# A change to a kernel

A Trainium2 kernel in Tile. Each change is traced through the code before it is run; then its result is given, and at the end why.

## The inputs

From the reference program:

~~~python
D_MODEL = 1024
BATCH = 1
SEQ = 1024
DEPTH = 1
HEAD_DIM = 64
A_HEADS = 8
A_KV_HEADS = 2
A_GROUP = A_HEADS // A_KV_HEADS
B_HEADS = 8
A_Q_W = A_HEADS * HEAD_DIM
A_KV_W = A_KV_HEADS * HEAD_DIM
B_W = B_HEADS * HEAD_DIM
MIX_W = A_Q_W + B_W
D_IN = A_Q_W + 2 * A_KV_W + 3 * B_W
WINDOW = 128
BLK = 128
ROPE_THETA = 500000.0
ROT_DIM = HEAD_DIM // 4
GRID_W = 64
NA_KH = 8
NA_KW = 16
D_FF = 2816
CONV_W = 3
EPS = 1e-6
kernel_name = "hybrid_window_gqa_neighbourhood_convffn"
_drawn_inputs = setup_inputs
def setup_inputs(seed: int = 0) -> dict:
    key = jax.random.key(seed)
    ks = jax.random.split(key, 16)
    f32 = jnp.float32
    nrm = lambda k, shape, s: jax.random.normal(k, shape, f32) * s
    return {
        "x": jax.random.normal(ks[0], (BATCH, SEQ, D_MODEL), f32),
        "norm_mix": 1.0 + nrm(ks[1], (DEPTH, D_MODEL), 0.02),
        "w_in": nrm(ks[2], (DEPTH, D_MODEL, D_IN), D_MODEL ** -0.5),
        "sink": nrm(ks[3], (DEPTH, A_HEADS), 0.5),
        "rpb": nrm(ks[4], (DEPTH, B_HEADS, 2 * NA_KH - 1, 2 * NA_KW - 1), 0.1),
        "norm_a": 1.0 + nrm(ks[5], (DEPTH, A_Q_W), 0.02),
        "norm_b": 1.0 + nrm(ks[6], (DEPTH, B_W), 0.02),
        "w_out": nrm(ks[7], (DEPTH, MIX_W, D_MODEL), MIX_W ** -0.5),
        "norm_ffn": 1.0 + nrm(ks[8], (DEPTH, D_MODEL), 0.02),
        "w_gate": nrm(ks[9], (DEPTH, D_MODEL, D_FF), D_MODEL ** -0.5),
        "w_up": nrm(ks[10], (DEPTH, D_MODEL, D_FF), D_MODEL ** -0.5),
        "conv_w": nrm(ks[11], (DEPTH, CONV_W, D_FF), CONV_W ** -0.5),
        "conv_b": nrm(ks[12], (DEPTH, D_FF), 0.02),
        "w_down": nrm(ks[13], (DEPTH, D_FF, D_MODEL), D_FF ** -0.5),
        "norm_final": 1.0 + nrm(ks[14], (D_MODEL,), 0.02),
    }
def setup_inputs(seed=0):
    import zlib
    import numpy as np
    out = dict(_drawn_inputs(seed))
    spreads = {}
    factors = {'sink': 8.0,
     'norm_a': 5.099,
     'norm_b': 5.049,
     'norm_ffn': 5.244,
     'conv_b': 7.326,
     'norm_final': 2.87}
    for name, (base, spread) in spreads.items():
        noise = np.random.default_rng([zlib.crc32(name.encode()), seed]).standard_normal(out[name].shape)
        drawn = base * np.exp(spread * noise) if base else spread * noise
        out[name] = __import__('jax').numpy.asarray(drawn.astype(out[name].dtype))
    for name, factor in factors.items():
        out[name] = (out[name] * factor).astype(out[name].dtype)
    return out
~~~

## The kernel

This version passes the check below. Parts that the changes do not touch are left out, as marked.

~~~python
from contextlib import ExitStack
import concourse.bass as bass
import concourse.tile as tile
from concourse import mybir
F32 = mybir.dt.float32
F32R = mybir.dt.float32r
AF = mybir.ActivationFunctionType
ALU = mybir.AluOpType
PSUM = bass.MemoryType.PSUM
D, S, HD = 1024, 1024, 64
KT = D // 128
NB = S // 128
HALF = 512
ROT = 16
DFF = 2816
FT = DFF // 128
GROUP = 4
EPS = 1e-6
MASKED = 1e30
LAG, LATE = 3, 13
FILL0, FILL1 = 22, 12
RATES = [43, 50, 21, 21, 21, 21, 13, 19, 20, 17]
SPARE = (3, 6)
AHEAD = 2
EVA = (1, 3, 5, 8)
WARM = 8
REST = 11
ROWS, GW, KH, KW = 16, 64, 8, 16
RPB_W = 2 * KW - 1
RPB_LEN = RPB_W * (2 * ROWS - 1)
RAW_LEN = RPB_W * (ROWS - 1) + 24
C_NMIX, C_NFFN, C_NFIN, C_NA, C_NB, C_CW, C_CB, C_SINK = 0, 8, 16, 24, 28, 32, 98, 120
C_END = 128
K_ID, K_MA, K_MB, K_SCALE, K_END = 0, 128, 512, 1152, 1153
def hybrid_layer(tc, xT, w_in, w_out, w_gate, w_up, w_down, small, sink, rpb, consts, rope, out):
    nc = tc.nc
    with ExitStack() as ctx:
        pool = lambda name, bufs, **kw: ctx.enter_context(tc.tile_pool(name=name, bufs=bufs, **kw))
        cpool = pool("const", 1)
        lpool = pool("long", 1)
        psum = pool("psum", 2, space=PSUM)
        attention_pools = ctx.enter_context(ExitStack())
        inner = lambda name, bufs: attention_pools.enter_context(tc.tile_pool(name=name, bufs=bufs))
        wpool = inner("weights", 3)
        tpool = inner("temps", 3)
        apool = inner("att", 2)
        spool = inner("stats", 6)
        slots = {"xg": 16, "op": 14, "mix": 8, "rstd": 1}
        def big(name, tag, dt=F32):
            return lpool.tile([128, S], dt, name=name, tag=tag, bufs=slots[tag])
        def tmp(name, dt=F32, n=S):
            return tpool.tile([128, n], dt, name=name, tag="t", padded_shape=[128, S + 2])
        def bank(name, tag):
            return psum.tile([128, HALF], F32, name=name, tag=tag)
        f32 = lambda ap: ap.bitcast(F32)
        tsl = lambda h: slice(h * HALF, (h + 1) * HALF)
        col = lambda c: par[:, c:c + 1]
        par = cpool.tile([128, C_END], F32, name="par")
        nc.scalar.dma_start(par[:, 0:C_SINK], small)
        ones = cpool.tile([128, 128], F32, name="ones")
        nc.gpsimd.memset(ones, 1.0 / D)
        eps = cpool.tile([128, 1], F32, name="eps")
        nc.gpsimd.memset(eps, EPS)
        cst = cpool.tile([128, K_END], F32, name="cst")
        ident = cst[:, K_ID:K_ID + 128]
        def load_x(k, parts=1):
            xt = big("xt", "op")
            n = S // parts
            for i in range(parts):
                nc.sync.dma_start(xt[:, i * n:(i + 1) * n], xT[k, :, i * n:(i + 1) * n])
            return xt
        head = [[wpool.tile([128, 4, 128], dt, name="w0", tag=tag, bufs=n) for dt, tag, n in ((F32, "raw", 2), (F32R, "whi", 3), (F32R, "wlo", 3))] for _ in range(2)]
# ... lines 73 to 75 left out
        xts = [load_x(0, 2), load_x(1, 2)]
        ctx.enter_context(tc.manual_schedule(engines={mybir.EngineType.PE}))
        warm = cpool.tile([128, 1], F32, name="warm")
        nc.scalar.activation(warm, eps, AF.Square)
        warm_ps = psum.tile([128, HALF], F32, name="warm_ps", tag="pt")
        for _ in range(WARM):
            nc.tensor.matmul(warm_ps[:, 0:128], ones, ones, start=True, stop=True)
        def fetch_w(src):
            raw = wpool.tile([128, 4, 128], F32, name="raw", tag="raw", bufs=2)
            nc.sync.dma_start(raw, src)
            return raw
        def halve_w(raw):
            hi, lo = (wpool.tile([128, 4, 128], F32R, name=n, tag=n) for n in ("whi", "wlo"))
            nc.scalar.activation(hi, raw, AF.Copy)
            nc.vector.tensor_tensor(lo, raw, f32(hi[:, :, :]), op=ALU.subtract)
            return [(hi[:, j, :], lo[:, j, :]) for j in range(4)]
        def load_w(src):
            return halve_w(fetch_w(src))
        def block(ps, w, x, h, first, last):
            nc.tensor.matmul(ps, w[0], x[0][:, tsl(h)], start=first, stop=False)
            nc.tensor.matmul(ps, w[0], x[1][:, tsl(h)], start=False, stop=False)
            nc.tensor.matmul(ps, w[1], x[0][:, tsl(h)], start=False, stop=last)
        def product(ps, ws, xs, h):
            for i, (w, x) in enumerate(zip(ws, xs, strict=True)):
                block(ps, w, x, h, i == 0, i == len(ws) - 1)
                yield
        def split_scaled(src, scale, name, tag):
            hi, lo = big(name + "h", tag, F32R), big(name + "l", tag, F32R)
            nc.scalar.activation(hi, src, AF.Copy, scale=scale)
            nc.vector.scalar_tensor_tensor(lo, src, scale, f32(hi[:, :]), op0=ALU.mult, op1=ALU.subtract)
            return hi, lo
        def split(src, name, tag):
            hi, lo = big(name + "h", tag, F32R), big(name + "l", tag, F32R)
            nc.scalar.activation(hi, src, AF.Copy)
            nc.vector.tensor_tensor(lo, src, f32(hi[:, :]), op=ALU.subtract)
            return hi, lo
        def squares(tiles, engine):
            acc = None
            for t in tiles:
                s2 = tmp("sq")
                nc.scalar.activation(s2, t, AF.Square)
                if acc is not None:
                    engine.tensor_tensor(s2, s2, acc, op=ALU.add)
                acc = s2
            return acc
        def inverse_narrow(sqs, dim, tag, n=4):
            ps = bank("ss", tag)
            for i, sq in enumerate(sqs):
                for c in range(n):
                    nc.tensor.matmul(ps[:, c:c + 1], sq[:, c * 128:(c + 1) * 128], ones[:, 0:1], start=c == 0 and i == 0,
                                     stop=i == len(sqs) - 1, skip_group_check=True)
            v = cpool.tile([128, 4], F32, name="v4", tag="v4", bufs=4)
            nc.scalar.activation(v[:, 0:n], ps[:, 0:n], AF.Sqrt, bias=eps, scale=float(D) / dim)
            nc.vector.reciprocal(v[:, 0:n], v[:, 0:n])
            return v
        def widen(v, tag, n=4):
            wide = bank("sw", tag)
            for c in range(n):
                nc.tensor.matmul(wide[:, c * 128:(c + 1) * 128], v[:, c:c + 1].to_broadcast([128, 128]), ident,
                                 start=c == 0, stop=True, skip_group_check=True)
            return wide
        def evacuate(t, ps, h, grid):
            if not grid:
                nc.vector.tensor_tensor(t[:, tsl(h)], ps, rstd1[:, tsl(h)], op=ALU.mult)
            else:
                v = lambda ap: ap.rearrange("p (r b c) -> p r b c", b=NB, c=8)
                o = t[:, :].rearrange("p (b r c) -> p r b c", r=ROWS, c=8)[:, 8 * h:8 * h + 8]
                nc.vector.tensor_tensor(o, v(ps[:, :]), v(rstd1[:, tsl(h)]), op=ALU.mult)
        folded = []
        def rotate(t, n):
            m = slice(0, n)
            f, u = folded[0]
            folded.append(folded.pop(0))
            rows = lambda s: t[4 * s:n:8].rearrange("a (c w) -> a c w", w=128)
            fold = lambda s: f[m, s]
            for s in range(2):
                (nc.scalar, nc.sync)[s].dma_start(fold(s), rows(s))
            for s in range(2):
                nc.vector.tensor_tensor(u[m, s], f[m, 1 - s], rs[m, s], op=ALU.mult)
            nc.vector.tensor_tensor(f[m], f[m], rc[m], op=ALU.mult)
            nc.vector.tensor_tensor(f[m], f[m], u[m], op=ALU.add)
            for s in range(2):
                nc.sync.dma_start(rows(s), fold(s))
        def split_pair(t):
            a, b = big("q", "op", F32R), big("q", "op", F32R)
            nc.scalar.activation(a, t, AF.Copy, scale=-HD ** -0.5)
            lo = t[:, :].bitcast(F32R)
            nc.vector.scalar_tensor_tensor(lo, t, -HD ** -0.5, f32(a[:, :]), op0=ALU.mult, op1=ALU.subtract)
            nc.sync.dma_start(f32(b[0:64, :]), f32(a[64:128, :]))
            nc.sync.dma_start(f32(b[64:128, :]), t[64:128])
            nc.sync.dma_start(f32(a[64:128, :]), t[0:64])
            return [a, b]
        def split_first(t):
            a, b = big("q", "op", F32R), big("q", "op", F32R)
            for x, hi, lo in ((a, slice(0, 64), slice(64, 128)), (b, slice(64, 128), slice(0, 64))):
                nc.scalar.activation(x[hi], t[hi], AF.Copy, scale=-HD ** -0.5)
                nc.vector.scalar_tensor_tensor(x[lo], t[hi], -HD ** -0.5, f32(x[hi, :]), op0=ALU.mult, op1=ALU.subtract)
            return [a, b]
        def split_first_k(t):
            a, b = big("ka", "op", F32R), big("kb", "op", F32R)
            up, down = slice(0, 64), slice(64, 128)
            nc.scalar.activation(a[up], t[up], AF.Copy)
            nc.vector.tensor_tensor(b[up], t[up], f32(a[up, :]), op=ALU.subtract)
            nc.vector.tensor_tensor(a[down], t[up], f32(a[up, :]), op=ALU.subtract)
            nc.scalar.activation(b[down], t[up], AF.Copy)
            return a, b
        def split_qk(t):
            a, b, q = big("ka", "op", F32R), big("kb", "op", F32R), big("q", "op", F32R)
            by = cst[:, K_SCALE:K_SCALE + 1]
            nc.scalar.activation(a, t, AF.Copy, scale=by)
            nc.vector.scalar_tensor_tensor(b, t, by, f32(a[:, :]), op0=ALU.mult, op1=ALU.subtract)
            nc.sync.dma_start(f32(q[0:64, :]), f32(a[0:64, :]))
            nc.sync.dma_start(f32(q[64:128, :]), f32(b[0:64, :]))
            nc.sync.dma_start(f32(a[0:64, :]), f32(b[64:128, :]))
            nc.sync.dma_start(f32(b[0:64, :]), f32(a[64:128, :]))
            return q, (a, b)
        def split_k(t, e):
            a, b = big("ka", "op", F32R), big("kb", "op", F32R)
            o = 64 - e
            nc.scalar.activation(a[e:e + 64], t[e:e + 64], AF.Copy)
            nc.sync.dma_start(f32(b[o:o + 64, :]), f32(a[e:e + 64, :]))
            nc.vector.tensor_tensor(b[e:e + 64], t[e:e + 64], f32(a[e:e + 64, :]), op=ALU.subtract)
            nc.sync.dma_start(f32(a[o:o + 64, :]), f32(b[e:e + 64, :]))
            return a, b
        def split_v(t, halves):
            v = [big("v", "op", F32R) for _ in halves]
            for g in range(2):
                ps = bank("vt", "pt")
                for c in range(4):
                    nc.tensor.transpose(ps[:, c * 128:(c + 1) * 128], t[:, (4 * g + c) * 128:(4 * g + c + 1) * 128], ident)
                for i, e in enumerate(halves):
                    src = ps[:, :].rearrange("p (c w) -> p c w", w=128)[:, :, e * 64:e * 64 + 64]
                    dst = v[i][:, :].rearrange("p (c w) -> p c w", w=128)[:, 4 * g:4 * g + 4]
                    nc.scalar.activation(dst[:, :, 0:64], src, AF.Copy)
                    nc.vector.tensor_tensor(dst[:, :, 64:128], src, f32(dst[:, :, 0:64]), op=ALU.subtract)
            return [x[:, :].rearrange("p (c w) -> p c w", w=128) for x in v]
        qa, ka, va, qb, kb, vb = {}, {}, {}, {}, {}, {}
        mix = [None] * 8
        def post(m, t):
            if m < 6:
                g, i = divmod(m, 3)
                if i == 0:
                    va[g] = split_v(t, (1,))[0]
                    rotate(t, 64)
                    ka[g] = split_k(t, 0) if g else split_first_k(t)
                else:
                    rotate(t, 128)
                    qa[g, i - 1] = split_pair(t) if g else split_first(t)
            else:
                hp, i = divmod(m - 6, 3)
                if i == 0:
                    vb[2 * hp], vb[2 * hp + 1] = split_v(t, (0, 1))
                else:
                    h = 2 * hp + i - 1
                    qb[h], kb[h] = split_qk(t)
        def near(b):
            return [c for c in (b - 1, b, b + 1) if 0 <= c < NB]
        def scores(q, k, b):
            cs = near(b)
            n = 128 * len(cs)
            ps = bank("s", "s")
            qs = q[:, b * 128:(b + 1) * 128]
            for i in range(2):
                nc.tensor.matmul(ps[:, 0:n], qs, k[i][:, cs[0] * 128:cs[0] * 128 + n], start=i == 0, stop=i == 1)
            return ps, n
        pairs = [0]
        def pair_tile(spare=False):
            pairs[0] += 1
            if spare and pairs[0] % 7 in SPARE:
                return lpool.tile([128, 2, 386], F32, name="p", tag="mix", bufs=slots["mix"], padded_shape=[128, 2, 512])
            return apool.tile([128, 2, 386], F32, name="p", tag="p", bufs=5)
        def softmax(st, j, ps, n, bias, nsink=None):
            w = lambda ap: ap.rearrange("p (c w) -> p c w", w=128)
            p = st["p"]
            with tc.high_priority(offset=50):
                nm = spool.tile([128, 1], F32, name="nm")
                if j == 0:
                    st["sm"], st["n"] = spool.tile([128, 2], F32, name="sm"), [n, n]
# ... lines 254 to 256 left out
                nc.vector.tensor_tensor_reduce(
                    out=w(p[:, j, 0:n]), in0=w(ps[:, 0:n]), in1=bias, scale=1.0, scalar=3e38 if nsink is None else nsink[:, j:j + 1],
                    op0=ALU.add, op1=ALU.min, accum_out=nm)
                e = n if nsink is None else n + 1
                nc.scalar.activation(p[:, j, 0:e], p[:, j, 0:e], AF.Exp, bias=nm, scale=-1.0, accum_out=sm[:, j:j + 1])
                if j == 1:
                    nc.vector.reciprocal(sm, sm)
                    for i, m in enumerate(st["n"]):
                        nc.gpsimd.tensor_scalar(p[:, i, 0:m], p[:, i, 0:m], sm[:, i:i + 1], 1.0, op0=ALU.mult, op1=ALU.mult)
        def split_pt(ps, n):
            ph = apool.tile([128, HALF], F32R, name="ph", tag="ph")
            pl = apool.tile([128, HALF], F32R, name="pl", tag="pl")
            nc.scalar.activation(ph[:, 0:n], ps[:, 0:n], AF.Copy)
            nc.vector.tensor_tensor(pl[:, 0:n], ps[:, 0:n], f32(ph[:, 0:n]), op=ALU.subtract)
            return ph, pl
        def unit_window(g, b):
# ... lines 273 to 277 left out
            def q_step(j):
                def go():
                    if j % 2 == 0:
                        st["p"] = pair_tile(True)
                    ps, _ = scores(qa[g, j // 2][j % 2], ka[g], b)
                    softmax(st, j % 2, ps, n, mask, nsink[:, 4 * g + j - j % 2:4 * g + j - j % 2 + 2])
                    ps4[j] = st["p"][:, j % 2, :]
                return go
            def t_step(i):
                def go():
# ... lines 288 to 293 left out
                    def v_step():
                        o, v = st["o"], va[g]
                        nc.tensor.matmul(o, v[:, cs[i], :], ph, start=i == 0, stop=False)
                        nc.tensor.matmul(o, v[:, cs[i], :], pl, start=False, stop=i == len(cs) - 1)
                        if i == len(cs) - 1:
                            leave()
                    return v_step
                return go
            def leave():
                ot = apool.tile([128, 2, 128], F32, name="ot", tag="ot", bufs=1, padded_shape=[128, 4, 128])
                o4 = st["o"][:, :].rearrange("p (j w) -> p j w", w=128)
                for e in range(2):
                    me, other = slice(64 * e, 64 * e + 64), slice(64 - 64 * e, 128 - 64 * e)
                    nc.scalar.activation(ot[me], o4[other, e::2, :], AF.Copy)
                    for i in range(2):
                        if mix[2 * g + i] is None:
                            mix[2 * g + i] = big("mixa", "mix")
                        nc.vector.tensor_tensor(mix[2 * g + i][me, b * 128:(b + 1) * 128], o4[me, e + 2 * i, :], ot[me, i, :], op=ALU.add)
            return [q_step(j) for j in range(4)], [t_step(i) for i in range(len(cs))]
        def bias_tiles(h):
            raw = apool.tile([128, RAW_LEN], F32, name="rr", tag="rr", bufs=1)
            src = bass.AP(tensor=rpb.tensor, offset=rpb.offset + h * RPB_LEN, ap=[[RPB_W, ROWS], [1, 8], [1, RAW_LEN]])
            nc.sync.dma_start(raw, src)
            x = apool.tile([128, 5, 128], F32, name="xb", tag="xb")
            a = raw[:, 0:1]
            view = lambda d0, step, n: bass.AP(
                tensor=a.tensor, offset=a.offset + RAW_LEN - 1 - 8 * (d0 + 1),
                ap=[list(a.ap[0]), [-8 * step, n], [-RPB_W, ROWS], [-1, 8]])
            mk = cst[:, K_MB:K_MB + 640].rearrange("p (v r c) -> p v r c", r=ROWS, c=8)
# ... lines 323 to 327 left out
        def units_grid(h):
# ... lines 329 to 332 left out
            def q_step(b):
                def go():
                    if b == 0:
                        bias_of[h] = bias_of.pop(h, None) or bias_tiles(h)
                    if b == 4 and h < 7:
                        bias_of[h + 1] = bias_tiles(h + 1)
                    x = bias_of[h]
                    if b % 2 == 0:
                        st["p"] = pair_tile()
                    sel = slice(2, 5, 2) if b == 0 else slice(0, 3, 2) if b == NB - 1 else slice(1, 4)
                    ps, n = scores(qb[h], kb[h], b)
                    softmax(st, b % 2, ps, n, x[:, sel, :])
                    ps4[b] = st["p"][:, b % 2, :]
                return go
            def t_step(c):
                def go():
# ... lines 349 to 356 left out
                    def v_step():
                        for half in range(2):
# ... lines 359 to 361 left out
                            lo, hi = (inb[0] - bs[0]) * 128, (inb[-1] - bs[0] + 1) * 128
                            dst = st["o"][half][:, (inb[0] % 4) * 128:(inb[-1] % 4 + 1) * 128]
                            final = c == (4 if half == 0 else NB - 1)
                            nc.tensor.matmul(dst, vb[h][:, c, :], ph[:, lo:hi], start=not st["begun"][half], stop=False, skip_group_check=True)
                            nc.tensor.matmul(dst, vb[h][:, c, :], pl[:, lo:hi], start=False, stop=final, skip_group_check=True)
                            st["begun"][half] = True
                            if final:
# ... lines 369 to 371 left out
            def leave(half):
                i = 4 + h // 2
                if mix[i] is None:
                    mix[i] = big("mixb", "mix")
                ot = apool.tile([128, HALF], F32, name="ot", tag="ot", bufs=1)
                w = lambda ap: ap.rearrange("p (b r c) -> p b r c", r=ROWS, c=8)
                o = st["o"][half]
                nc.scalar.activation(ot[me], o[other], AF.Copy)
                dst = mix[i][me, :].rearrange("p (r b c) -> p b r c", b=NB, c=8)[:, 4 * half:4 * half + 4]
                nc.vector.tensor_tensor(dst, w(o[me, :]), w(ot[me, :]), op=ALU.add)
            chunks = [[0], [1, 2], [3, 4], [5, 6, 7]]
            return [([q_step(2 * i), q_step(2 * i + 1)], [t_step(c) for c in chunks[i]]) for i in range(4)]
        done = set()
        mg, h1, norm = [None] * 8, [None] * KT, {}
        class Project:
            def __init__(self, m):
                self.m, self.grid = m, m >= 6
            def load(self):
                raw, self.raw = (fetch_w(w_in[self.m, :, k:k + 4, :]) for k in (0, 4))
                self.w = halve_w(raw)
            def load_rest(self):
                self.w += halve_w(self.raw)
            def run(self):
                self.t = tmp("t")
                if self.m < 17:
                    for h in range(2):
                        ps = bank("pj", "pj")
                        yield from product(ps, self.w, xg, h)
                        with tc.high_priority(offset=500):
                            evacuate(self.t, ps, h, self.grid)
                else:
                    ps = [bank("pj", "pj") for _ in range(2)]
                    for k in range(KT):
                        for h in range(2):
                            block(ps[h], self.w[k], xg[k], h, k == 0, k == KT - 1)
                            yield
                        if k % 2:
                            mg[k // 2] = split(mix[k // 2], "mg", "xg")
                    for h in range(2):
                        evacuate(self.t, ps[h], h, self.grid)
            def post(self):
                post(self.m, self.t)
                done.add(self.m)
        class OutA:
            def __init__(self, d):
                self.d = d
            def load(self):
                self.w = load_w(w_out[self.d, :, 0:4, :])
            def load_rest(self):
                pass
            def run(self):
                d = self.d
                h1[d] = big("h1", "mix" if d < 4 else "op")
                xt = tmp("xr")
                nc.sync.dma_start(xt, xT[d])
                for h in range(2):
                    ps = bank("pj", "pj")
                    yield from product(ps, self.w, mg[0:4], h)
                    with tc.high_priority(offset=500):
                        nc.vector.tensor_tensor(h1[d][:, tsl(h)], ps, xt[:, tsl(h)], op=ALU.add)
            def post(self):
                pass
        xg, first = [None] * KT, [Project(0), Project(1)]
        def split_x(k, h):
            g = col(C_NMIX + k)
            hi, lo = (t[:, tsl(h)] for t in xg[k])
            nc.scalar.activation(hi, xts[k][:, tsl(h)], AF.Copy, scale=g)
            nc.vector.scalar_tensor_tensor(lo, xts[k][:, tsl(h)], g, f32(hi), op0=ALU.mult, op1=ALU.subtract)
        def first_w(ks):
            for raw, hi, lo in head:
                nc.scalar.activation(hi[:, ks], raw[:, ks], AF.Copy)
                nc.vector.tensor_tensor(lo[:, ks], raw[:, ks], f32(hi[:, ks]), op=ALU.subtract)
        for k in range(2):
# ... lines 445 to 449 left out
        for h in range(2):
            split_x(1, h)
        for p, (_, hi, lo) in zip(first, head):
            p.w = [(hi[:, j, :], lo[:, j, :]) for j in range(4)]
        for k in range(2, 4):
            xts.append(load_x(k))
        for p in first:
            p.w += load_w(w_in[p.m, :, 4:8, :])
        for k in range(4, KT):
# ... lines 459 to 461 left out
        nsink = cpool.tile([128, 8], F32, name="nsink")
        nc.vector.tensor_scalar(nsink, par[:, C_SINK:C_END], -1.0, None, op0=ALU.mult)
        quarters = lambda t: t[:, :].rearrange("p (a s w) -> p a s w", a=4, s=2)
        turns = quarters(big("turns", "mix"))
        rc, rs = turns[:, 0], turns[:, 1]
        nc.sync.dma_start(turns[:, 0:2], rope)
        t = quarters(big("f", "mix"))
        folded += [(t[:, 0], t[:, 1]), (t[:, 2], t[:, 3]), (turns[:, 2], turns[:, 3])]
        banks = [[bank("pj", "pj") for _ in range(2)], [bank("o", "o") for _ in range(2)]]
        acc = None
        for k in range(KT):
            if k > 1:
                xg[k] = split_scaled(xts[k], col(C_NMIX + k), "xg", "xg")
            for h in range(2):
                for p, ps in zip(first, banks):
                    block(ps[h], p.w[k], xg[k], h, k == 0, k == KT - 1)
        acc = squares(xts, nc.vector)
        jobs = [Project(m) for m in range(2, 18)] + [OutA(d) for d in range(KT)]
        third = jobs[0]
        raw, hi, lo = big("raw3", "mix"), big("whi3", "mix", F32R), big("wlo3", "mix", F32R)
        nc.sync.dma_start(raw, w_in[third.m].rearrange("p k c -> p (k c)"))
        nc.scalar.activation(hi, raw, AF.Copy)
        nc.vector.tensor_tensor(lo, raw, f32(hi[:, :]), op=ALU.subtract)
        third.w = [(hi[:, 128 * k:128 * k + 128], lo[:, 128 * k:128 * k + 128]) for k in range(KT)]
        third.t = tmp("t")
        ps3 = [bank("s", "s") for _ in range(2)]
        for _ in product(ps3[0], third.w, xg, 0):
            pass
        rstd1 = big("rstd1", "rstd")
        vs1 = [inverse_narrow([acc[:, tsl(h)]], D, "pt") for h in range(2)]
        rest3 = product(ps3[1], third.w, xg, 1)
        for _ in range(3):
            next(rest3)
        for h in range(2):
            nc.scalar.activation(rstd1[:, tsl(h)], widen(vs1[h], "pt"), AF.Copy)
        for p, ps in zip(first, banks):
            p.t = tmp("t")
            for h in range(2):
                evacuate(p.t, ps[h], h, False)
            if p is first[0]:
                jobs[1].load()
                jobs[1].load_rest()
        for _ in rest3:
            pass
        for p in first:
            with tc.high_priority(offset=400):
                p.post()
        for h in range(2):
            evacuate(third.t, ps3[h], h, False)
        live = {"op": 0}
        needs = lambda m: 2 if m < 6 and m % 3 else 2 if m >= 6 and m % 3 == 0 else 3
        waiting = [third]
        def settle(age):
            while waiting and (len(waiting) > 1 or age >= (LATE if waiting[0].m == 3 else LAG)):
                m = waiting[0].m
                if live["op"] + needs(m) > slots["op"]:
                    break
                live["op"] += needs(m)
                with tc.high_priority(offset=400 if m == 2 else 0):
                    waiting.pop(0).post()
        aux = {}
        def rest():
            for i, job in enumerate(jobs[1:]):
                if i + 2 < len(jobs):
                    jobs[i + 2].load()
                for n, _ in enumerate(job.run()):
                    yield True
                    if n == REST and i + 2 < len(jobs):
                        jobs[i + 2].load_rest()
                    settle(n)
                    if (i, n) in aux:
                        aux[i, n]()
                if isinstance(job, Project):
                    waiting.append(job)
                while len(waiting) > 2:
                    settle(0)
                    if len(waiting) > 2:
                        yield False
        def square_a():
            norm["sq"] = squares(mix[0:4], nc.vector)
        def narrow_a():
            norm["v"] = [inverse_narrow([norm["sq"][:, tsl(h)]], 512, "pt") for h in range(2)]
        def wide_a():
            live["op"] += 1
            norm["a"] = big("rstda", "op")
            for h in range(2):
                nc.scalar.activation(norm["a"][:, tsl(h)], widen(norm["v"][h], "pt"), AF.Copy)
        def normed_a(i):
            return lambda: nc.vector.scalar_tensor_tensor(
                mix[i], mix[i], col(C_NA + i), norm["a"], op0=ALU.mult, op1=ALU.mult)
        aux[11, 8], aux[12, 6], aux[12, 12] = square_a, narrow_a, wide_a
        for i in range(4):
            aux[13, 3 * i + 3] = normed_a(i)
        filler = rest()
        live["op"] = sum(needs(m) for m in (0, 1))
        def fill(n):
            while n > 0 and next(filler, False):
                n -= 1
        units = []
        for g in range(2):
            for b in range(NB):
                q, t = unit_window(g, b)
                units.append((q, t, [3 * g, 3 * g + 1, 3 * g + 2] if b == 0 else [], 0, 1))
        for h in range(8):
            for i, (q, t) in enumerate(units_grid(h)):
                units.append((q, t, [6 + 3 * (h // 2), 7 + h + h // 2] if i == 0 else [], 1, 2))
        fill(FILL0)
        rates = RATES
        flat = []
        for u, (q, t, need, kind, ahead) in enumerate(units):
            flat.append((q, t, need, kind))
        debt = 0.0
        def start(u):
            return [(flat[u][2], s) for s in flat[u][0]]
        order = []
        queue_q = [(u, s) for u in range(len(flat)) for s in flat[u][0]]
        qpos = 0
        def q_until(u, limit):
            nonlocal qpos
            res = []
            while qpos < len(queue_q) and queue_q[qpos][0] <= u and len(res) < limit:
                res.append(queue_q[qpos])
                qpos += 1
            return res
        def run_q(items):
            for u, s in items:
                while any(m not in done for m in flat[u][2]):
                    assert next(filler)
                s()
        sums = {}
        def square_b(u):
            if u == 40:
                sums["b"] = big("sqb", "op")
                nc.scalar.activation(sums["b"], mix[4], AF.Square)
            s2 = tmp("sq")
            nc.scalar.activation(s2, mix[5 if u == 40 else 6], AF.Square)
            nc.vector.tensor_tensor(sums["b"], sums["b"], s2, op=ALU.add)
        pend = None
        run_q(q_until(1, 4 + AHEAD))
        fill(FILL1)
        for u in range(len(flat)):
# ... lines 603 to 616 left out
            for what, e in events:
# ... lines 618 to 627 left out
                debt -= int(debt)
            live["op"] -= 7 if u in (7, 15) else 4 if u >= 16 and u % 4 == 3 else 0
        fill(2)
        pend()
        last = tmp("sq")
        with tc.high_priority(offset=500):
            for h in range(2):
                nc.scalar.activation(last[:, tsl(h)], mix[7][:, tsl(h)], AF.Square)
                nc.vector.tensor_tensor(last[:, tsl(h)], last[:, tsl(h)], sums["b"][:, tsl(h)], op=ALU.add)
        def load_wo(d, pools):
            raw = pools.tile([128, 4, 128], F32, name="raw", tag="raw", bufs=2 if pools is wpool else 3, padded_shape=[128, 4 if pools is wpool else 8, 128])
            nc.sync.dma_start(raw, w_out[d, :, 4:8, :])
            t = big("wo", "op", F32R)[:, :].rearrange("p (s j c) -> p s j c", s=2, c=128)
            nc.scalar.activation(t[:, 0], raw, AF.Copy)
            nc.vector.tensor_tensor(t[:, 1], raw, f32(t[:, 0]), op=ALU.subtract)
            return [(t[:, 0, j, :], t[:, 1, j, :]) for j in range(4)]
        fill(5)
        with tc.high_priority(offset=500):
            vb2 = [inverse_narrow([last[:, tsl(h)]], 512, "pt") for h in range(2)]
        fill(4)
        mg[4:8] = [(big("mgh", "xg", F32R), big("mgl", "xg", F32R)) for _ in range(4)]
        for h in range(2):
            wide = widen(vb2[h], "pt")
            for i in range(4):
                x = mix[4 + i][:, tsl(h)]
                hi, lo = (t[:, tsl(h)] for t in mg[4 + i])
                nc.vector.scalar_tensor_tensor(x, x, col(C_NB + i), wide, op0=ALU.mult, op1=ALU.mult)
                nc.scalar.activation(hi, x, AF.Copy)
                nc.vector.tensor_tensor(lo, x, f32(hi), op=ALU.subtract)
            if h == 0:
# ... lines 658 to 664 left out
        spilled = [dram.tile([128, S], F32, name="h1d", tag=f"h1d{d}") for d in range(KT)]
        half = lambda name: fpool.tile([128, HALF], F32, name=name, tag="tt", bufs=6)
        def split_w(src, n):
            pad = [128, 4, 128]
            hi = fpool.tile([128, n, 128], F32R, name="whi", tag="wh", bufs=9, padded_shape=pad)
            lo = fpool.tile([128, n, 128], F32R, name="wlo", tag="wl", bufs=9, padded_shape=pad)
            nc.scalar.activation(hi, src, AF.Copy)
            nc.vector.tensor_tensor(lo, src, f32(hi[:, :, :]), op=ALU.subtract)
            return [(hi[:, j, :], lo[:, j, :]) for j in range(n)]
        def load_raw(src, n):
            raw = fpool.tile([128, n, 128], F32, name="raw", tag="raw", bufs=3, padded_shape=[128, KT, 128])
            nc.sync.dma_start(raw, src)
            return raw
        def group(ps, ws, xs, first, last):
            for i, (w, x) in enumerate(zip(ws, xs, strict=True)):
                nc.tensor.matmul(ps, w[0], x[0], start=first and i == 0, stop=False, skip_group_check=True)
                nc.tensor.matmul(ps, w[0], x[1], start=False, stop=False, skip_group_check=True)
                nc.tensor.matmul(ps, w[1], x[0], start=False, stop=last and i == len(ws) - 1, skip_group_check=True)
        def operand(src, tag):
            t = big("hg", tag, F32R)
            nc.scalar.activation(t[:, 0:HALF], src, AF.Copy)
            nc.vector.tensor_tensor(t[:, HALF:S], src, f32(t[:, 0:HALF]), op=ALU.subtract)
            return t[:, 0:HALF], t[:, HALF:S]
        K1, K2 = range(0, 4), range(4, 8)
        B, W = {}, {}
        late, total = [], [None, None]
        at = lambda k, h: h1[k][:, tsl(h)]
        def settle_out():
            d, h, ps = late.pop(0)
            nc.vector.tensor_tensor(at(d, h), ps, at(d, h), op=ALU.add)
            nc.scalar.dma_start(spilled[d][:, tsl(h)], at(d, h))
            s2 = half("s2")
            nc.scalar.activation(s2, at(d, h), AF.Square)
            if total[h] is not None:
                nc.vector.tensor_tensor(s2, s2, total[h], op=ALU.add)
            total[h] = s2
        def normed(h, wide, ds):
            for d in ds:
                nc.vector.scalar_tensor_tensor(at(d, h), at(d, h), col(C_NFFN + d), wide, op0=ALU.mult, op1=ALU.mult)
        def pure(f):
            raw = load_raw(w_gate[f], KT)
            W[f, "11"], W[f, "12"] = split_w(raw[:, 0:4], 4), split_w(raw[:, 4:8], 4)
        HEAD = 4
        FH = FT // 2
        FO = [f for k in range(FH) for f in (k, k + FH)]
        sub = lambda o, x, y: nc.vector.tensor_tensor(o, x, y, op=ALU.subtract)
        wsum = [fpool.tile([128, 4, 128], F32, name="ws", tag="tt", bufs=6) for _ in range(HEAD)]
        def head_weights(i, name):
            f, t = FO[i], wsum[i]
            if name == "s1":
                u = load_raw(w_up[f], KT)
                nc.vector.tensor_tensor(t, u[:, 0:4], u[:, 4:8], op=ALU.add)
            elif name == "s2":
                g = load_raw(w_gate[f, :, 0:4], 4)
# ... lines 719 to 750 left out
        class Weights:
            def __init__(self, f):
                self.f = f
                self.steps = [self.load, self.w11, self.w12, self.s1, self.s2, self.s4, self.s3, self.a22]
            def put(self, name, src):
                W[self.f, name] = split_w(src, 4)
            def load(self):
                self.g, self.u = load_raw(w_gate[self.f], KT), load_raw(w_up[self.f], KT)
            def w11(self):
                self.put("11", self.g[:, 0:4])
            def w12(self):
                self.put("12", self.g[:, 4:8])
            def s1(self):
                self.t = fpool.tile([128, 4, 128], F32, name="ws", tag="tt", bufs=6)
                nc.vector.tensor_tensor(self.t, self.u[:, 0:4], self.u[:, 4:8], op=ALU.add)
                self.put("s1", self.t)
            def s2(self):
                nc.vector.tensor_tensor(self.t, self.t, self.g[:, 0:4], op=ALU.subtract)
                self.put("s2", self.t)
            def s4(self):
                nc.vector.tensor_tensor(self.t, self.g[:, 4:8], self.t, op=ALU.subtract)
                self.put("s4", self.t)
            def s3(self):
                s = fpool.tile([128, 4, 128], F32, name="ws", tag="tt", bufs=6)
                nc.vector.tensor_tensor(s, self.g[:, 0:4], self.u[:, 0:4], op=ALU.subtract)
                self.put("s3", s)
            def a22(self):
                self.put("22", self.u[:, 4:8])
            def step(self, n=1):
                for _ in range(n):
                    if self.steps:
                        self.steps.pop(0)()
        class Gated:
            def __init__(self, f, y="o", z="s"):
                self.f, self.tags, self.gs = f, (y, z), None
            def p1(self):
                self.x = bank("x", "pj")
                group(self.x, W[self.f, "11"], B[1, 1], True, True)
                self.c = big("c", "op")
                nc.scalar.activation(self.c[:, 0:HALF], self.x, AF.Copy)
            def p2(self):
                group(self.x, W[self.f, "12"], B[2, 1], False, True)
                self.gs = self.gs or big("gs", "mix")
                nc.scalar.activation(self.gs[:, 0:HALF], self.x, AF.Copy)
            def p5(self):
                self.y = bank("y", self.tags[0])
                group(self.y, W[self.f, "s1"], B["t1"], True, True)
                nc.vector.tensor_tensor(self.c[:, HALF:S], self.y, self.c[:, 0:HALF], op=ALU.add)
            def p6(self):
                self.z = bank("z", self.tags[1])
                group(self.z, W[self.f, "s2"], B["t2"], True, True)
                self.gs = self.gs or big("gs", "mix")
                nc.vector.tensor_tensor(self.gs[:, HALF:S], self.z, self.c[:, 0:HALF], op=ALU.add)
            def p3(self):
                group(self.y, W[self.f, "s4"], B[2, 2], False, True)
                nc.vector.tensor_tensor(self.gs[:, HALF:S], self.y, self.gs[:, HALF:S], op=ALU.add)
            def conv(self):
                f, gs = self.f, self.gs
                cw = lambda i: col(C_CW + 3 * f + i)
                self.cv = cv = big("cv", "op")
                nc.scalar.activation(cv, gs, AF.Identity, bias=col(C_CB + f), scale=cw(1))
                nc.vector.scalar_tensor_tensor(cv[:, 1:S], gs[:, 0:S - 1], cw(0), cv[:, 1:S], op0=ALU.mult, op1=ALU.add)
                nc.vector.scalar_tensor_tensor(cv[:, 0:S - 1], gs[:, 1:S], cw(2), cv[:, 0:S - 1], op0=ALU.mult, op1=ALU.add)
                nc.scalar.activation(cv, cv, AF.Silu)
            def p7(self):
                group(self.z, W[self.f, "s3"], B["t3"], False, True)
                nc.vector.tensor_tensor(self.c[:, HALF:S], self.z, self.c[:, HALF:S], op=ALU.add)
            def p4(self):
                group(self.z, W[self.f, "22"], B["t4"], False, True)
                u = self.c
                nc.vector.tensor_tensor(u[:, 0:HALF], self.z, u[:, 0:HALF], op=ALU.add)
                nc.vector.tensor_tensor(u, u, self.cv, op=ALU.mult)
                k = self.f % FH
                if self.f < FH:
                    first_of[k] = u
                    sub(u[:, HALF:S], u[:, HALF:S], u[:, 0:HALF])
                    keep(u, ("11", k), ("t1", k))
                else:
                    keep(u, ("21", k), ("22", k))
        FH = FT // 2
        X, first_of = {}, {}
        def keep(t, *names):
            d = dram.tile([128, HALF * len(names)], F32, name="x", tag="x" + "_".join(f"{n}{k}" for n, k in names))
            nc.scalar.dma_start(d, t)
            for i, name in enumerate(names):
                X[name] = d[:, i * HALF:(i + 1) * HALF]
        def sums(unit):
            k = unit.f % FH
            a, b = first_of.pop(k), unit.c
            t = big("t23", "mix")
            sub(t[:, 0:HALF], b[:, HALF:S], a[:, HALF:S])
            sub(t[:, HALF:S], t[:, 0:HALF], a[:, 0:HALF])
            keep(t, ("t2", k), ("t3", k))
            t4 = half("t4")
            sub(t4, b[:, 0:HALF], t[:, 0:HALF])
            keep(t4, ("t4", k))
# ... lines 847 to 897 left out
        NP = KT // 2
        PARTS = [(0, 4), (4, 4), (8, 3)]
        PRODUCTS = [("11", "11"), ("12", "21"), ("s1", "t1"), ("s2", "t2"), ("s4", "22"), ("s3", "t3"), ("22", "t4")]
# ... lines 901 to 908 left out
        def down_raw(p, j, c):
            f, n = PARTS[c]
            raw = fpool.tile([128, 2, n, 128], F32, name="raw", tag="raw", bufs=3, padded_shape=[128, 2, 4, 128])
            of = {"11": (0, 0), "12": (0, 1), "21": (1, 0), "22": (1, 1)}
            parts = {"s1": ("21", "22"), "s2": ("11",), "s4": ("12",), "s3": ("11", "21")}.get(PRODUCTS[p][0], (PRODUCTS[p][0],))
            for i, name in enumerate(parts):
                row, kh = of[name]
                nc.sync.dma_start(raw[:, i], w_down[j + NP * row, :, FH * kh + f:FH * kh + f + n, :])
            raws[p, j, c] = raw
        def down_weights(p, j, c):
# ... lines 919 to 921 left out
            if name[0] == "s":
# ... lines 923 to 925 left out
                        sum_tiles[at_tile] = big("sum", "op")[:, :].rearrange("p (k c) -> p k c", c=128)
                    kept[j, c] = sum_tiles[at_tile][:, k0:k0 + n]
                src = kept.get((j, c), src)
                if name == "s3":
                    src = fpool.tile([128, 4, 128], F32, name="ws", tag="tt", bufs=6)[:, 0:n]
# ... lines 931 to 934 left out
        def x_load(p, k):
            t = big("xd", "xg" if counts[0] % (2 * FH) < 16 else "op", F32R)
            counts[0] += 1
            nc.sync.dma_start(f32(t[:, HALF:S]), X[PRODUCTS[p][1], k])
            xraw[p, k] = t
        def x_split(p, k):
            t = xraw.pop((p, k))
            hi, lo = t[:, 0:HALF], t[:, HALF:S]
            nc.scalar.activation(hi, f32(lo), AF.Copy)
            nc.vector.tensor_tensor(lo, f32(lo), f32(hi), op=ALU.subtract)
            xs[p, k] = hi, lo
        loaded, made = [0], [0]
        def prepare(loads, weights):
            while loaded[0] < min(loads, len(order)):
                down_raw(*order[loaded[0]])
                loaded[0] += 1
            while made[0] < min(weights, len(order)):
                down_weights(*order[made[0]])
                made[0] += 1
# ... lines 954 to 1004 left out
        def residual(d, h):
            nc.sync.dma_start(res[d][:, tsl(h)], spilled[d][:, tsl(h)])
        def add_first(d, h):
            nc.vector.tensor_tensor(res[d][:, tsl(h)], c_at(d % NP), res[d][:, tsl(h)], op=ALU.add)
# ... lines 1009 to 1012 left out
        at_res = lambda d, h, cols: res[d][:, h * HALF + cols.start:h * HALF + cols.stop]
        def add(d, h, ps, cols=whole):
            x = at_res(d, h, cols)
            nc.vector.tensor_tensor(x, ps[:, cols], x, op=ALU.add)
        def square(d, h):
            s2 = half("s2")
            nc.scalar.activation(s2, res[d][:, tsl(h)], AF.Square)
            if h in sq:
                nc.vector.tensor_tensor(s2, s2, sq[h], op=ALU.add)
            sq[h] = s2
        APART = (2, 5)
        def scaled(d, h):
            x = res[d][:, tsl(h)]
            nc.scalar.activation(x, x, AF.Copy, scale=col(C_NFIN + d))
        def finish(h, v, cols=whole, split=False):
            n = (cols.stop - cols.start) // 128
            wide, again = widen(v, "pt", n), widen(v, "pt", n)
            copy = half("wide")
            nc.scalar.activation(copy[:, cols], again[:, 0:128 * n], AF.Copy)
            for i, d in enumerate([d for d in range(KT) if d not in APART] + list(APART)):
                x = at_res(d, h, cols)
                if d in APART:
                    nc.gpsimd.tensor_tensor(x, x, copy[:, cols], op=ALU.mult)
                else:
                    nc.vector.scalar_tensor_tensor(x, x, col(C_NFIN + d), wide[:, 0:128 * n], op0=ALU.mult, op1=ALU.mult)
                (nc.scalar if split and i % 2 else nc.sync).dma_start(out[d, :, h * HALF + cols.start:h * HALF + cols.stop], x)
        def leave(p, j, ps):
            lo, hi = j, j + NP
            if p == 0:
                nc.scalar.activation(c_at(j), ps, AF.Copy)
            else:
                d, h = {1: (lo, 0), 2: (hi, 1), 3: (lo, 1), 4: (lo, 1), 5: (hi, 1), 6: (hi, 0)}[p]
                add(d, h, ps)
                if p in (1, 4, 5, 6):
                    square(d, h)
        def leave_quarter(j, ps, cols):
            x = at_res(j + NP, 0, cols)
            add(j + NP, 0, ps, cols)
            s2 = parts[cols.start, j] = half("s2")[:, cols]
            nc.scalar.activation(s2, x, AF.Square)
            if j + NP < KT - 1:
                nc.vector.tensor_tensor(s2, s2, sq[0][:, cols], op=ALU.add)
# ... lines 1055 to 1103 left out
        first = quarters[1].start
        finish(0, inverse_narrow([parts[first, 2], parts[first, 3]], D, "s", 2), quarters[1], True)
_ROT_ORDER = [0] * HD
# ... lines 1107 to 1109 left out
def _column_order():
    import numpy as np
    a, order = np.arange(64), np.array(_ROT_ORDER)
    tiles = []
    for g in range(2):
        q = [64 * h + order for h in range(4 * g, 4 * g + 4)]
        tiles += [512 + 64 * g + order, 640 + 64 * g + a] + q
    for hp in range(4):
        tiles.append(768 + 1024 + 128 * hp + np.arange(128))
        for h in (2 * hp, 2 * hp + 1):
            tiles.append(np.concatenate([768 + 64 * h + a, 768 + 512 + 64 * h + a]))
    return np.concatenate(tiles)
# ... lines 1122 to 1168 left out
def kernel(**inputs):
# ... lines 1170 to 1174 left out
    for name, a in _layout(inputs).items():
        arrays[f"in_{name}_dram"] = a
        args.append(nc.dram_tensor(f"in_{name}_dram", a.shape, mybir.dt.from_np(a.dtype), kind="ExternalInput").ap())
    args.append(nc.dram_tensor("out_0_dram", (KT, 128, S), F32, kind="ExternalOutput").ap())
# ... lines 1179 to 1184 left out
~~~

## The check

Each version is built for the chip and then run in the instruction-level simulator with its race detector on. The run must end, and the outputs must be finite and agree with the reference within bounds. A version can fail by a data race, a semaphore race, a deadlock, NaN or inf, wrong values, a read of memory that it has not written, or a refusal by the build. The simulator fills memory that was never written with NaN and refuses most reads of bytes that still belong to an earlier tile. Tile gives a tile its slot at its first write; tiles of one tag take their slots in the order in which the code first writes them, while other ready work may be reordered; a deadlock over slots is found when the kernel is built. The race detector takes semaphore waits and drains, with what follows from them, as order. Queue order serves between TensorE's matmuls and transposes, except in the row-tile case below; on another engine it does not order a compute instruction's write after an earlier compute instruction's read, whatever the distance. It also counts as data races, when nothing orders them, two engines on one PSUM bank and 32-partition quadrant, reads included; two matmuls from different row tiles of one tiling mode into one bank and quadrant; and two Pool instructions in which different Q7 cores both read or both write the same 16 partitions, the cores being counted from each operand's start partition. A wait on an engine's compute instruction covers its earlier compute instructions. Most reads of SBUF or PSUM bytes last written under another tensor's name are refused, padding included.

## Change 1, to the kernel above

~~~diff
--- before.py
+++ after.py
@@ -134,9 +134,15 @@
                 nc.tensor.matmul(wide[:, c * 128:(c + 1) * 128], v[:, c:c + 1].to_broadcast([128, 128]), ident,
                                  start=c == 0, stop=True, skip_group_check=True)
             return wide
+        mark = {}
+        def behind(*names):
+            stack = ExitStack()
+            for n in names:
+                stack.enter_context(tc.issue_after(mark[n].ins))
+            return stack
         def evacuate(t, ps, h, grid):
             if not grid:
-                nc.vector.tensor_tensor(t[:, tsl(h)], ps, rstd1[:, tsl(h)], op=ALU.mult)
+                mark["copied"] = nc.vector.tensor_tensor(t[:, tsl(h)], ps, rstd1[:, tsl(h)], op=ALU.mult)
             else:
                 v = lambda ap: ap.rearrange("p (r b c) -> p r b c", b=NB, c=8)
                 o = t[:, :].rearrange("p (b r c) -> p r b c", r=ROWS, c=8)[:, 8 * h:8 * h + 8]
@@ -168,7 +174,7 @@
         def split_first(t):
             a, b = big("q", "op", F32R), big("q", "op", F32R)
             for x, hi, lo in ((a, slice(0, 64), slice(64, 128)), (b, slice(64, 128), slice(0, 64))):
-                nc.scalar.activation(x[hi], t[hi], AF.Copy, scale=-HD ** -0.5)
+                mark["stack"] = nc.scalar.activation(x[hi], t[hi], AF.Copy, scale=-HD ** -0.5)
                 nc.vector.scalar_tensor_tensor(x[lo], t[hi], -HD ** -0.5, f32(x[hi, :]), op0=ALU.mult, op1=ALU.subtract)
             return [a, b]
         def split_first_k(t):
@@ -206,21 +212,26 @@
                 for i, e in enumerate(halves):
                     src = ps[:, :].rearrange("p (c w) -> p c w", w=128)[:, :, e * 64:e * 64 + 64]
                     dst = v[i][:, :].rearrange("p (c w) -> p c w", w=128)[:, 4 * g:4 * g + 4]
-                    nc.scalar.activation(dst[:, :, 0:64], src, AF.Copy)
+                    mark["value"] = nc.scalar.activation(dst[:, :, 0:64], src, AF.Copy)
                     nc.vector.tensor_tensor(dst[:, :, 64:128], src, f32(dst[:, :, 0:64]), op=ALU.subtract)
             return [x[:, :].rearrange("p (c w) -> p c w", w=128) for x in v]
         qa, ka, va, qb, kb, vb = {}, {}, {}, {}, {}, {}
         mix = [None] * 8
+        def turn(m, t):
+            g, i = divmod(m, 3)
+            if i == 0:
+                va[g] = split_v(t, (1,))[0]
+            rotate(t, 64 if i == 0 else 128)
+        def stacks(m, t):
+            g, i = divmod(m, 3)
+            if i == 0:
+                ka[g] = split_k(t, 0) if g else split_first_k(t)
+            else:
+                qa[g, i - 1] = split_pair(t) if g else split_first(t)
         def post(m, t):
             if m < 6:
-                g, i = divmod(m, 3)
-                if i == 0:
-                    va[g] = split_v(t, (1,))[0]
-                    rotate(t, 64)
-                    ka[g] = split_k(t, 0) if g else split_first_k(t)
-                else:
-                    rotate(t, 128)
-                    qa[g, i - 1] = split_pair(t) if g else split_first(t)
+                turn(m, t)
+                stacks(m, t)
             else:
                 hp, i = divmod(m - 6, 3)
                 if i == 0:
@@ -505,20 +516,27 @@
             pass
         for p in first:
             with tc.high_priority(offset=400):
-                p.post()
+                turn(p.m, p.t)
         for h in range(2):
             evacuate(third.t, ps3[h], h, False)
+        with tc.high_priority(offset=400):
+            turn(third.m, third.t)
+            with behind("value"):
+                nc.scalar.activation(warm, eps, AF.Exp)
         live = {"op": 0}
         needs = lambda m: 2 if m < 6 and m % 3 else 2 if m >= 6 and m % 3 == 0 else 3
-        waiting = [third]
+        waiting = []
+        def make_stacks(job):
+            with tc.high_priority(offset=400):
+                stacks(job.m, job.t)
+            done.add(job.m)
         def settle(age):
             while waiting and (len(waiting) > 1 or age >= (LATE if waiting[0].m == 3 else LAG)):
                 m = waiting[0].m
                 if live["op"] + needs(m) > slots["op"]:
                     break
                 live["op"] += needs(m)
-                with tc.high_priority(offset=400 if m == 2 else 0):
-                    waiting.pop(0).post()
+                waiting.pop(0).post()
         aux = {}
         def rest():
             for i, job in enumerate(jobs[1:]):
@@ -526,11 +544,22 @@
                     jobs[i + 2].load()
                 for n, _ in enumerate(job.run()):
                     yield True
+                    if i == 0:
+                        if n == 8:
+                            with behind("copied"):
+                                for p in first:
+                                    make_stacks(p)
+                        continue
                     if n == REST and i + 2 < len(jobs):
                         jobs[i + 2].load_rest()
                     settle(n)
                     if (i, n) in aux:
                         aux[i, n]()
+                if i == 0:
+                    with behind("stack"):
+                        jobs[2].load_rest()
+                    with behind("copied"):
+                        make_stacks(third)
                 if isinstance(job, Project):
                     waiting.append(job)
                 while len(waiting) > 2:
@@ -553,7 +582,7 @@
         for i in range(4):
             aux[13, 3 * i + 3] = normed_a(i)
         filler = rest()
-        live["op"] = sum(needs(m) for m in (0, 1))
+        live["op"] = sum(needs(m) for m in range(3))
         def fill(n):
             while n > 0 and next(filler, False):
                 n -= 1
~~~

### Trace

**Step 1. The diff, hunk by hunk.**
- `mark`/`behind`: a dict of instructions, and a stack of `tc.issue_after` contexts. Each adds a NoSync edge on the marked instruction's own engine.
- `evacuate`: the non-grid VectorE multiply, PSUM to `t`, is stored as `mark["copied"]`.
- `split_first`: its ScalarE copy is stored as `mark["stack"]`; tag `op`.
- `split_v`: its ScalarE copy out of the `pt` bank is stored as `mark["value"]`.
- `post` for m < 6 is cut into `turn` (values, rotation) and `stacks` (the `ka`/`qa` splits).
- After the first projections: only `turn` for jobs 0, 1 and 2, plus an added `activation(warm, eps, AF.Exp)`. `waiting` starts empty.
- `rest()`, i == 0: at n == 8, the stacks of jobs 0 and 1 behind `"copied"`. After the run, `jobs[2].load_rest()` behind `"stack"` and the stacks of job 2 behind `"copied"`.
- `live["op"]` starts with the needs of three jobs.

**Step 2. Marks and names.** Is each mark set before `behind` looks it up? `"value"` is set by `turn(0, ...)`, where m = 0 gives i = 0 and calls `split_v`. `"copied"` is set by `evacuate(p.t, ps[h], h, False)`. `"stack"` is set by `make_stacks(first[1])`, since `stacks(1, t)` takes `split_first`; that runs at n == 8, before the run ends. All three exist. `make_stacks` reads `job.m` and `job.t`, set for `first` and `third`.

**Step 3. The added Exp.** `warm` is [128, 1] F32 in SBUF, and `eps` was filled by `nc.gpsimd.memset(eps, EPS)`. Both are legal for ScalarE, and the Exp result feeds no printed output. The edge to `"value"` names the last `split_v` copy, for m = 0, as jobs 1 and 2 have i = 1 and 2. That copy waits on transposes of `first[0].t`, which do not depend on the Exp.

**Step 4. The `op` count.** Before: 3 + 2 = 5, with 2 more added when job 2 settled. Now `needs(0)+needs(1)+needs(2)` = 3 + 2 + 2 = 7 at once, and job 2 never enters `waiting`. The later totals match. For group 0 the subtraction stays 7.

**Step 5. Which evacuation is `"copied"` at n == 8?** For i = 0 the job is `jobs[1]`, `Project(3)`. `self.m < 17`, so `run` does h = 0 first, yielding n = 0 to 7 for eight K tiles. On the resume after n = 7, `evacuate(self.t, ps, 0, False)` runs and replaces `mark["copied"]`. Then h = 1 takes its bank, issues one block and yields n = 8. The mark is therefore the first write of job 3's `t`. After the run (n = 15 was last) it is the h = 1 evacuation of the same tile.

**Step 6. Slots of tag `t`.** `tmp` draws from `tpool`, `inner("temps", 3)`, with no `bufs` override, so there are three slots. The tiles around this point, in first-write order:
- the `sq` tiles of `squares(xts, nc.vector)`; the last is released after `inverse_narrow` reads it;
- `first[0].t`, written by its evacuation;
- `first[1].t`, likewise;
- `third.t`, written by `evacuate(third.t, ps3[h], h, False)`;
- job 3's `t`, first written by the evacuation found in step 5.

The fourth projection tile needs one of the first three to be released.

**Step 7. Who still reads the first three?** A tile is released after all of its accessors.
- `first[0].t`: `split_first_k` has `nc.vector.tensor_tensor(b[up], t[up], ...)` and another for `a[down]`, both on VectorE.
- `first[1].t`: `split_first` has `nc.vector.scalar_tensor_tensor(x[lo], t[hi], ...)`, on VectorE.
- `third.t`: the same `split_first` form, since m = 2 is g = 0, i = 2.

`rotate` works through `folded` and writes back into the same `t`, so it makes no new tile and frees nothing.

**Step 8. Can those readers go before the job 3 evacuation?** In the passing version they can: the whole `p.post()` of jobs 0 and 1 is traced before `rest()` starts, with no edge to job 3. Now they are traced inside `with behind("copied"):`. `issue_after` adds an edge to the marked instruction from every instruction the block traces on its engine. The mark is on VectorE, and so are the reads of step 7. Hence:
- evacuation of job 3, h = 0, needs a slot of tag `t`;
- `first[0].t` frees its slot only after VectorE reads that must follow that evacuation;
- `first[1].t` has the same condition;
- `third.t` waits for VectorE reads that must follow job 3's h = 1 evacuation, later still.

All three slots are pinned behind the instruction that asks for one. This is a cycle.

**Step 9. Does priority or another slot break it?** `high_priority(offset=400)` changes order only among ready work, and the edge keeps the stacks from becoming ready. The ScalarE copies in the stacks carry no edge from this block, but releasing a tile needs its VectorE readers too. The `sq` slots are already counted as free in step 6, and the three projection tiles refill them. Could job 3 take its slot before `third.t`? First writes of a tag keep code order, and `third.t` is evacuated before `filler` is created. Even with all `sq` tiles gone, three slots cannot hold four live tiles.

**Step 10. Remaining places.**
- `jobs[2].load_rest()` behind `"stack"`: `whi` and `wlo` have three slots; job 3 holds two and `jobs[2].load()` one, so this needs job 3's first half-weights back after its h = 1 matmuls. By itself this would resolve, but its edge to `"stack"` leads to a copy that belongs to the blocked region.
- PE is under `manual_schedule`. Job 3's own matmuls can be issued, but the next projection's bank of tag `pj` needs job 3's evacuation.
- The left-out lines of `unit_window`, `t_step` and `softmax` come later and cannot release the three `t` tiles.

**Step 11. Weighing.** The cycle uses only printed lines: three `temps` slots, the mark moved onto job 3's first write, and VectorE readers of all three older tiles placed behind it. It holds on every schedule and needs no timing. No build rule or unwritten read was found ahead of it. The forecast is a deadlock over slots of tag `t`, found while the kernel is being scheduled.

Verdict before the run: it deadlocks (chance of passing: 4 in 100).

### Result

The version deadlocked.

~~~text
DeadlockException: Deadlock detected!
Tile p_903 (needed by I-909, InstTensorCopy from kernel.py::267) is waiting for a slot of tag 'p' (without tag= or offset=, a tile's tag is its name) of pool 'att' (bufs=5); all of that tag's slots are held by p_567, p_585, p_713, p_764, p_849.
Tile raw_541 (needed by I-542, InstDMACopy from kernel.py::85) is waiting for a slot of tag 'raw' (without tag= or offset=, a tile's tag is its name) of pool 'weights' (bufs=2); all of that tag's slots are held by raw_458, raw_539.
Tile rr_2883 (needed by I-2884, InstDMACopy from kernel.py::327) is waiting for a slot of tag 'rr' (without tag= or offset=, a tile's tag is its name) of pool 'att' (bufs=1); all of that tag's slots are held by rr_2618.
Tile xb_2620 (needed by I-2621, InstTensorTensor from kernel.py::335) is waiting for a slot of tag 'xb' (without tag= or offset=, a tile's tag is its name) of pool 'att' (bufs=2); all of that tag's slots are held by xb_2184, xb_2343.
Tile t_464 (needed by I-490, InstTensorTensor from kernel.py::145) is waiting for a slot of tag 't' (without tag= or offset=, a tile's tag is its name) of pool 'temps' (bufs=3); all of that tag's slots are held by t_316, t_381, t_396.
Tile pj_548 (needed by I-549, InstMatmult from kernel.py::95) is waiting for a slot of tag 'pj' (without tag= or offset=, a tile's tag is its name) of pool 'psum' (bufs=2); all of that tag's slots are held by pj_465, pj_491.
If the tiles on a line above must be live at the same time, raise bufs= for their tag or give some of them another tag.
  line 1208, in kernel: with tile.TileContext(nc) as tc:
~~~

## Trying a fix

Steps 5 to 9 found it. The message's `t_464`, whose first write is I-490 at line 145, waits on three `temps` slots held by `t_316`, `t_381`, `t_396`: the projection tiles whose VectorE readers the `n == 8` mark pins behind I-490. `pj_548` likely waits downstream.

~~~diff
--- before.py
+++ after.py
@@ -520,4 +520,5 @@
         for h in range(2):
             evacuate(third.t, ps3[h], h, False)
+        mark["third"] = mark["copied"]
         with tc.high_priority(offset=400):
             turn(third.m, third.t)
@@ -547,5 +548,5 @@
                     if i == 0:
                         if n == 8:
-                            with behind("copied"):
+                            with behind("third"):
                                 for p in first:
                                     make_stacks(p)
~~~

The stacks of jobs 0 and 1 now follow the evacuation of `third.t`, which already has a slot, so they can release two `t` slots before job 3 writes. Job 3's later mark may then stay for the stacks of `third`, since job 3 uses another tile's slot. No tile or byte is added. The remaining risk is a second cycle through `load_rest` behind `"stack"`, or a slot of `op`; the count of seven argues against the latter. Chance of passing: 86 in 100.

The patched version passed the check.

The run confirms that following the evacuation of `third.t` breaks the cycle, and that `load_rest` behind `"stack"` and the count of seven bring no second fault; nothing ran on a chip. The patch cures the fault and gives up only the edge to job 3's first evacuation. The cause's "whose VectorE readers the `n == 8` mark pins" holds for jobs 0 and 1; those of `third.t` follow the later mark.

## Why change 1 failed

The rule is step 7's: a tile's slot returns only after all its accessors. A write that needs a slot therefore cannot stand ahead of the reads that release it, when every holder's reads are ordered behind that write or a later one of the same tile. The message shows the holders and the waiter, not the rule.

The passing kernel has the same three slots, but it traced `p.post()` before job 3 and put no such edge on the readers of any projection tile, so they could free the slots.

On a chip. The build stops while the instructions are being ordered, so no program exists and nothing reaches a chip.

The trace in hindsight. The forecast was right. Step 8 decided it, on steps 5 to 7, and these hold. The message confirms three holders and one waiter, and step 10's waiting `pj` bank. Step 10's first concern, `load_rest` behind `"stack"`, is settled as no separate fault: the patched version keeps that edge and passes. It also keeps the stacks of `third` behind job 3's second evacuation, so that edge closes no cycle once the stacks of jobs 0 and 1 can go first. Step 10's remark on `unit_window`, `t_step` and `softmax` rested on left-out lines but decided nothing.

To carry over. When an ordering edge holds back readers of earlier tiles until a marked instruction, check whether that instruction, or one that must come before it, first writes a tile of the same tag, and count the live tiles ahead of it against `bufs`.
